# A change to a kernel

A Trainium2 kernel in Tile. Each change is traced through the code before it is run; then its result is given, and at the end why.

## The inputs

From the reference program:

~~~python
D_MODEL = 1024
BATCH = 1
SEQ = 512
DEPTH = 2
N_HEADS_A = 4
HEAD_DIM_A = 128
WIDTH_A = N_HEADS_A * HEAD_DIM_A
CONV_A = 4
CHUNK = 64
SSM_WIDTH = 512
SSM_GROUP = 16
N_GROUPS = SSM_WIDTH // SSM_GROUP
SSM_STATE = 64
D_IN_AB = 4 * WIDTH_A + 2 * N_HEADS_A + SSM_WIDTH
D_MIX_AB = WIDTH_A + SSM_WIDTH
POOL_WINDOWS = (2, 4, 8, 16)
POOL_GROUP = D_MODEL // len(POOL_WINDOWS)
MEM_LEN = 256
N_HEADS_X = 4
HEAD_DIM_X = D_MODEL // N_HEADS_X
D_FF = 2816
CONV_FFN = 3
RMS_EPS = 1e-6
N_EVEN = (DEPTH + 1) // 2
N_ODD = DEPTH // 2
kernel_name = "hybrid_deltanet_s5_pool_decoder"
~~~

The reference program's inputs, by name, type and shape:

~~~text
x: float32 [1, 512, 1024]
mem: float32 [1, 256, 1024]
norm_mix_g: float32 [2, 1024]
norm_xa_g: float32 [2, 1024]
norm_ffn_g: float32 [2, 1024]
norm_mem_g: float32 [1024]
norm_final_g: float32 [1024]
w_in_ab: float32 [1, 1024, 2568]
conv_qkv_a: float32 [1, 4, 1536]
a_log_a: float32 [1, 4]
dt_bias_a: float32 [1, 4]
onorm_g_a: float32 [1, 128]
ssm_lambda_re: float32 [1, 32, 64]
ssm_lambda_im: float32 [1, 32, 64]
ssm_b_re: float32 [1, 32, 64, 16]
ssm_b_im: float32 [1, 32, 64, 16]
ssm_c_re: float32 [1, 32, 16, 64]
ssm_c_im: float32 [1, 32, 16, 64]
ssm_d: float32 [1, 32, 16]
ssm_log_dt: float32 [1, 32]
w_glu_b: float32 [1, 512, 512]
b_glu_b: float32 [1, 512]
w_out_ab: float32 [1, 1024, 1024]
pool_w: float32 [1, 4, 256, 256]
pool_scale: float32 [1, 1024]
xa_wq: float32 [2, 1024, 1024]
xa_wkv: float32 [2, 1024, 2048]
xa_wo: float32 [2, 1024, 1024]
ffn_w_up: float32 [2, 1024, 5632]
ffn_conv: float32 [2, 3, 5632]
ffn_w_down: float32 [2, 2816, 1024]
~~~

## The kernel

This version passes the check below. Parts that the changes do not touch are left out, as marked.

~~~python
import math
from contextlib import ExitStack
import numpy as np
import concourse.bass as bass
import concourse.bacc as bacc
import concourse.tile as tile
from concourse import mybir
from concourse.bass_utils import run_bass_kernel_spmd
from concourse.masks import make_identity
F32 = mybir.dt.float32
F32R = mybir.dt.float32r
I32 = mybir.dt.int32
# ... lines 13 to 18 left out
MEM = 256
# ... lines 20 to 23 left out
EPS = 1e-6
# ... lines 25 to 32 left out
    SMALL[_n] = (_c, _w)
    _c += _w
NSMALL = _c
class Net:
    def __init__(self, tc, A, ctx):
        self.tc, self.nc, self.A = tc, tc.nc, A
        nc = self.nc
# ... lines 40 to 46 stand in the diff
        self.rp = P("rp", 2)
# ... lines 48 to 53 stand in the diff
        nc.scalar.dma_start(self.small, A["small"])
        self.ident = self.cp.tile([128, 128], F32, name="ident")
        make_identity(nc, self.ident)
        self.ones = self.cp.tile([128, 128], F32, name="ones")
        nc.gpsimd.memset(self.ones, 1.0)
    def sm(self, name, i=0, n=1):
        o, w = SMALL[name]
        return self.small[:, o + i : o + i + n]
    def nm(self, s):
        self.n += 1
        return f"{s}_{self.n}"
# ... lines 65 to 71 stand in the diff
    def _prep(self, i):
        nc = self.nc
        src = self.units[i]
        n = src.shape[1]
        raw = self.wp.tile([128, n], F32, tag="raw", bufs=3, name=self.nm("raw"))
        nc.sync.dma_start(raw, src)
        H = self.wp.tile([128, n], F32R, tag="wh", bufs=4, name=self.nm("wh"))
        L = self.wp.tile([128, n], F32R, tag="wl", bufs=4, name=self.nm("wl"))
        nc.scalar.copy(H, raw)
        nc.vector.tensor_tensor(L, raw, H.bitcast(F32), ALU.subtract)
# ... lines 82 to 92 left out
        mm(ps, wh, xh, start=start, stop=False)
        mm(ps, wh, xl, start=False, stop=False)
        mm(ps, wl, xh, start=False, stop=stop)
    def split_from(self, src, s="hl", shape=(128, T)):
        H = self.t(F32R, s + "h", shape)
        L = self.t(F32R, s + "l", shape)
        self.nc.scalar.copy(H, src)
        self.nc.vector.tensor_tensor(L, src, H.bitcast(F32), ALU.subtract)
        return H, L
    def rsqrt(self, v, n, s="rs"):
        nc = self.nc
        y = self.tiny(n, s)
        t = self.tiny(n, s + "t")
        hv = self.tiny(n, s + "v")
        nc.vector.tensor_scalar(y.bitcast(I32), v.bitcast(I32), 1, None, ALU.logical_shift_right)
        nc.vector.tensor_scalar(y.bitcast(I32), y.bitcast(I32), -1.0, float(0x5F3759DF), ALU.mult, ALU.add)
        nc.vector.tensor_scalar_mul(hv, v, -0.5)
        for _ in range(3):
            nc.vector.tensor_mul(t, y, y)
            nc.vector.tensor_mul(t, t, hv)
            nc.vector.scalar_tensor_tensor(y, t, 1.5, y, ALU.add, ALU.mult)
        return y
    def norm_begin(self, gname, gi, n=T):
        return dict(g=gname, gi=gi, n=n, hl=[], acc=None, cnt=0, last=None)
    def norm_tile(self, N, x, split=True, hl=None):
# ... lines 118 to 121 left out
        if split:
            g = self.sm(N["g"], N["gi"] * KT + k)
            H, L = hl or (self.t(F32R, "xh", (128, n)), self.t(F32R, "xl", (128, n)))
            nc.scalar.activation(H, x, AF.Copy, scale=g)
            nc.vector.scalar_tensor_tensor(L, x, g, H.bitcast(F32), ALU.mult, ALU.subtract)
            N["hl"].append((H, L))
# ... lines 128 to 137 left out
    def norm_end(self, N, eps=EPS, div=D):
        nc = self.nc
        nt = N["n"] // 128
        ps = self.psum("ss")
        for c in range(nt):
            nc.tensor.matmul(ps[:, c : c + 1], N["acc"][:, c * 128 : (c + 1) * 128], self.ones[:, 0:1], start=True, stop=True)
        v = self.tiny(nt, "ms")
        nc.vector.tensor_scalar(v, ps[:, :nt], 1.0 / div, eps, ALU.mult, ALU.add)
        N["r"] = self.rsqrt(v, nt)
        return N["r"]
    def row(self, r, cols, s="rB", sb=True):
        nc = self.nc
        ps = self.psum("row")
        for j, c in enumerate(cols):
            nc.tensor.matmul(ps[:, j * 128 : (j + 1) * 128], r[:, c : c + 1].to_broadcast([128, 128]), self.ident, start=True, stop=True)
# ... lines 153 to 156 left out
        nc.scalar.copy(B, ps[:, :n])
        return B
    def sel_const(self):
        self.sel = self.cp.tile([128, 32], F32R, name="sel")
        self.nc.vector.memset(self.sel.bitcast(F32), 0.0)
        for i in range(3):
            p = slice(32 * i, 32 * i + 32)
            self.nc.scalar.copy(self.sel[p, :], self.ident[p, p])
    def rows3(self, r, n):
        nc = self.nc
        v = nc.vector
        R = self.rp.tile([128, 128], F32, tag="R3", name=self.nm("R3"))
        v.memset(R, 0.0)
        t = self.tiny(n, "r3")
        part = lambda i: R[:, 32 * i : 32 * i + n]
        v.tensor_copy(part(0).bitcast(F32R), r)
        v.tensor_tensor(t, r, part(0), ALU.subtract)
        v.tensor_copy(part(1).bitcast(F32R), t)
        v.tensor_tensor(part(2).bitcast(F32R), t, part(1), ALU.subtract)
        ps = self.psum("R3")
        nc.tensor.transpose(ps[:, :128], R, self.ident)
        RT = self.rp.tile([128, 128], F32R, tag="RT", name=self.nm("RT"))
        nc.scalar.copy(RT, ps[:, :128])
        return RT
    def rowr(self, RT, cols):
        ps = self.psum("row")
        for j, c in enumerate(cols):
            self.nc.tensor.matmul(ps[:, j * 128 : (j + 1) * 128], self.sel[:, c : c + 1].to_broadcast([128, 128]), RT, start=True, stop=True)
        return ps
    def kv(self, out):
        nc = self.nc
        N = self.norm_begin("g_mem", 0, MEM)
        for q in range(2):
            H4, L4 = (self.zp.tile([128, 4, MEM], F32R, tag="z", name=self.nm("mz")) for _ in range(2))
# ... lines 191 to 197 left out
        r = rB = None
        for m in range(KT):
            w = self.w()
            ps = self.psum("kp")
            for k in range(KT):
                sl = slice(k * 128, (k + 1) * 128)
                self.mm3(ps[:, :MEM], (w[0][:, sl], w[1][:, sl]), N["hl"][k], k == 0, k == KT - 1)
                if k == 3 or (k == 7 and m != 1):
                    yield
# ... lines 207 to 211 left out
            if m == 1:
                rB = self.row(r, (0, 1))
# ... lines 214 to 216 left out
            for mm, pp in todo:
                if mm % 2 == 0:
                    tmp, H2, L2 = (self.t(d, q, (128, 2, MEM)) for d, q in ((F32, "kt"), (F32R, "kh"), (F32R, "kl")))
                e = mm % 2
                nc.vector.tensor_tensor(tmp[:, e, :], pp[:, :MEM], rB, ALU.mult)
                nc.scalar.copy(H2[:, e, :], tmp[:, e, :])
                nc.vector.tensor_tensor(L2[:, e, :], tmp[:, e, :], H2[:, e, :].bitcast(F32), ALU.subtract)
                ks.append((H2[:, e, :], L2[:, e, :]))
            if m == 1:
                yield
        for nb in range(2):
            pss = [self.psum("vp") for _ in range(2)]
            for q in range(4):
                w = self.w()
                for kk in range(2):
# ... lines 232 to 237 left out
                    if k < 7:
                        yield
            for mt in range(2):
                H = self.t(F32R, "vh")
                L = self.t(F32R, "vl")
                nc.scalar.activation(H, pss[mt], AF.Copy, scale=r[:, mt : mt + 1])
                nc.vector.scalar_tensor_tensor(L, pss[mt], r[:, mt : mt + 1], H.bitcast(F32), ALU.mult, ALU.subtract)
                vs.append((H, L))
            yield
    def attention(self, x, N, kv, after):
# ... lines 248 to 259 left out
        def S(h):
# ... lines 261 to 281 left out
            for c in range(4):
                pp = ptok[h][c // 2][:, c % 2, :]
# ... lines 284 to 316 left out
    def proj_residual(self, x, hl, after, lead, stages):
# ... lines 318 to 338 left out
        for m in range(lead, KT):
            part(m, 0, n)
            yield
    def ffn(self, l, x, N, after):
        nc = self.nc
        rB = None
        hid = []
        def up(j, half):
            return self.proj_ps(N)
        def taps(j, half, ps):
            h = self.t(F32, "h")
            nc.vector.tensor_tensor(h, ps, rB, ALU.mult)
# ... lines 351 to 353 left out
            nc.scalar.activation(a, h, AF.Copy, scale=cw(2))
            nc.vector.scalar_tensor_tensor(a[:, 1:], h[:, : T - 1], cw(1), a[:, 1:], ALU.mult, ALU.add)
            nc.vector.scalar_tensor_tensor(a[:, 2:], h[:, : T - 2], cw(0), a[:, 2:], ALU.mult, ALU.add)
            if half == 0:
                nc.scalar.activation(a, a, AF.Silu)
            return a
        def join(g, v):
            nc.vector.tensor_tensor(g, g, v, ALU.mult)
            hid.append(self.split_from(g, "f"))
        for gi, (j0, j1) in enumerate(GROUPS):
            hid.clear()
            for j in range(j0, j1):
                p0 = up(j, 0)
                if rB is None:
                    r = self.norm_end(N)
                    p1 = up(j, 1)
                    rB = self.row(r, range(4))
# ... lines 371 to 379 left out
    def pool_mixer(self, x, N, bg):
        nc = self.nc
        ws = [self.w(), self.w()]
        def mm(m):
            gi, e = m // 2, m % 2
            w = ws[gi // 2]
            ps = self.psum("pl")
# ... lines 387 to 392 left out
        self.run(bg, 3)
        rB = self.row(r, range(4))
        order = (0, 1, 6, 7, 4, 5, 2, 3)
        for m in order:
# ... lines 397 to 401 left out
            nc.vector.tensor_tensor(z, pss[m], rB, ALU.mult)
            cur, sh = z, 1
            while sh < win:
# ... lines 405 to 407 left out
                nc.scalar.copy(s[:, :sh], cur[:, :sh])
# ... lines 409 to 411 left out
            nc.vector.scalar_tensor_tensor(d, cur, 1.0 / win, z, ALU.mult, ALU.subtract)
            nc.vector.scalar_tensor_tensor(x[m], d, self.sm("pool_scale", m), x[m], ALU.mult, ALU.add)
            self.run(bg, 2)
    def run(self, bg, n=None):
        while n is None or n > 0:
            if next(bg, bg) is bg:
                return
            if n is not None:
                n -= 1
# ... lines 421 to 427 left out
    def final(self, x, N, out):
        nc = self.nc
        rB = self.row(self.norm_end(N), range(4))
        for m in range(KT):
            o = self.t(F32, "fo")
            nc.vector.scalar_tensor_tensor(o, x[m], self.sm("g_final", m), rB, ALU.mult, ALU.mult)
            nc.sync.dma_start(out[m], o)
    def exp_tiny(self, x, n, em1=False):
        nc = self.nc
        v = nc.vector
        xc, k, r, p = (self.tiny(n, s) for s in ("ex", "ek", "er", "ep"))
        v.tensor_scalar(xc, x, -87.0, 87.0, ALU.max, ALU.min)
        v.tensor_scalar(k, xc, 1.4426950408889634, 12582912.0, ALU.mult, ALU.add)
        v.tensor_scalar(k, k, 12582912.0, None, ALU.subtract)
        v.scalar_tensor_tensor(r, k, -0.693359375, xc, ALU.mult, ALU.add)
        v.scalar_tensor_tensor(r, k, 2.12194440e-4, r, ALU.mult, ALU.add)
        v.tensor_scalar_mul(p, r, 1.0 / 5040)
        for c in (720.0, 120.0, 24.0, 6.0, 2.0, 1.0):
            v.scalar_tensor_tensor(p, p, 1.0 / c, r, ALU.add, ALU.mult)
        v.tensor_scalar(xc.bitcast(I32), k, 127.0, 8388608.0, ALU.add, ALU.mult)
        o = self.tiny(n, "eo")
        if em1:
            v.tensor_mul(o, p, xc)
            v.scalar_tensor_tensor(o, xc, -1.0, o, ALU.add, ALU.add)
        else:
            v.scalar_tensor_tensor(o, p, 1.0, xc, ALU.add, ALU.mult)
        return o
    def log1p_tiny(self, e, n):
        v = self.nc.vector
        s, z, p = (self.tiny(n, q) for q in ("ls", "lz", "lp"))
# ... lines 458 to 467 left out
    def dn_consts(self):
        nc = self.nc
        self.triu = self.cp.tile([128, 128], F32, name="triu")
        nc.gpsimd.memset(self.triu, 1.0)
        nc.gpsimd.affine_select(self.triu, self.triu, pattern=[[1, 128]], base=0, channel_multiplier=-1, compare_op=ALU.is_ge, fill=0.0)
# ... lines 473 to 477 left out
    def proj_ps(self, N):
        w = self.w()
        ps = self.psum("in")
        for k in range(KT):
            sl = slice(k * 128, (k + 1) * 128)
            self.mm3(ps, (w[0][:, sl], w[1][:, sl]), N["hl"][k], k == 0, k == KT - 1)
        return ps
    def scaled(self, ps, rB, s):
        h = self.t(F32, s)
        self.nc.vector.tensor_tensor(h, ps, rB, ALU.mult)
        return h
    def proj_in(self, N, rB, s):
        return self.scaled(self.proj_ps(N), rB, s), rB
    def conv_silu(self, h, ci):
        nc = self.nc
        a = self.t(F32, "cv")
        cw = lambda i: self.sm("conv", ci * 4 + i)
        nc.scalar.activation(a, h, AF.Copy, scale=cw(3))
        for sh in (1, 2, 3):
            nc.vector.scalar_tensor_tensor(a[:, sh:], h[:, : T - sh], cw(3 - sh), a[:, sh:], ALU.mult, ALU.add)
        nc.scalar.activation(a, a, AF.Silu)
        return a
    def sumsq(self, tiles, s):
        nc = self.nc
        ps = self.psum(s)
        for h, x in enumerate(tiles):
            sq = self.t(F32, "sq")
            nc.scalar.activation(sq, x, AF.Square)
            for c in range(4):
                nc.tensor.matmul(ps[:, h * 4 + c : h * 4 + c + 1], sq[:, c * 128 : (c + 1) * 128], self.ones[:, 0:1], start=True, stop=True)
        return ps
    def mixer0(self, N, kv_out):
        nc = self.nc
        v = nc.vector
        CS = [slice(c * 128, (c + 1) * 128) for c in range(4)]
        b3 = lambda t: t.rearrange("p (c s) -> p c s", c=4)
        wba = self.mp.tile([128, KT, 8], F32, name="wba")
        nc.scalar.dma_start(wba, self.A["wba"].rearrange("p (k c) -> p k c", c=8))
        wb = self.zp.tile([128, KT, 128], F32R, tag="z", name="wb")
# ... lines 517 to 522 stand in the diff
        rB = self.row(r, range(4))
        kT = [self.conv_silu(self.scaled(kps[h], rB, "k"), 4 + h) for h in range(2)]
        psb = self.psum("ba")
        for k in range(KT):
            for i in range(2):
# ... lines 528 to 535 stand in the diff
        bt = self.tiny(32, "bt").rearrange("p (c j) -> p c j", c=4)
        v.tensor_copy(bt, psb[:, :, 32:40])
        v.tensor_tensor(bt, bt, psb[:, :, 0:8], ALU.add)
        ba = self.mp.tile([128, 32], F32, name="ba")
        v.tensor_tensor(ba.rearrange("p (j c) -> p c j", c=4), bt, r.rearrange("p (c o) -> p c o", o=1).to_broadcast([128, 4, 8]), ALU.mult)
        z = self.tiny(16, "z")
        for h in range(4):
            v.tensor_scalar(z[:, h * 4 : h * 4 + 4], ba[:, 16 + h * 4 : 20 + h * 4], self.sm("dt_bias", h), None, ALU.add)
        ein = self.tiny(36, "ein")
        v.tensor_scalar_mul(ein[:, 0:16], ba[:, 0:16], -1.0)
        na = self.tiny(16, "na")
        v.tensor_scalar_mul(na, z, -1.0)
        v.tensor_tensor(ein[:, 16:32], z, na, ALU.min)
        v.tensor_copy(ein[:, 32:36], self.sm("a_log", 0, 4))
        eo = self.exp_tiny(ein, 36)
        beta = self.mp.tile([128, 16], F32, name="beta")
        v.tensor_scalar(beta, eo[:, 0:16], 1.0, None, ALU.add)
        v.reciprocal(beta, beta)
        lp = self.log1p_tiny(eo[:, 16:32], 16)
# ... lines 555 to 566 stand in the diff
        G3 = self.mp.tile([128, 48], F32, name="G3")
        v.tensor_copy(G3[:, 0:16], psg[:, 0:16])
# ... lines 569 to 591 stand in the diff
            d = self.t(F32, "dec")
            for c in range(4):
# ... lines 594 to 627 stand in the diff
            Kb.append(kb)
            v.tensor_tensor(kb, kh, ps, ALU.mult)
        def amat(h):
            ps = self.psum("At")
            for c in range(4):
                nc.tensor.matmul(ps[:, CS[c]], KhT[h][:, CS[c]], Kb[h][:, CS[c]], start=True, stop=True)
            a = self.t(F32, "At")
            v.tensor_tensor(a, ps, decT[h], ALU.mult)
            At.append(a)
            for b in range(4):
                o = Zin[32 * b : 32 * b + 32, :, 4 * h : 4 * h + 4]
                i = b3(a)[32 * b : 32 * b + 32, :, 32 * b : 32 * b + 32]
                nc.scalar.copy(o.rearrange("p t c -> p c t"), i)
# ... lines 641 to 746 stand in the diff
                E = self.t(F32, "E")
                nc.gpsimd.tensor_tensor(b3(E), b3(At[h]), self.mk[:, lev : lev + 1, :].to_broadcast([128, 4, 128]), ALU.mult)
                ps = self.psum("Y")
                for c in range(4):
                    nc.tensor.matmul(ps[:, CS[c]], E[:, CS[c]], Xl[h][:, CS[c]], start=True, stop=True)
                Y = self.t(F32, "Y")
                nc.scalar.copy(Y, ps)
                Ys.append(Y)
            return Ys
        def Xstage(lev, Ys):
            for h in range(4):
                p2 = self.psum("Xu")
                for c in range(4):
                    nc.tensor.matmul(p2[:, CS[c]], Ys[h][:, CS[c]], Xu[h][:, CS[c]], start=True, stop=True)
                if lev == 0:
                    p1 = self.psum("Xl")
                    for c in range(4):
# ... lines 764 to 778 stand in the diff
            for c in range(4):
                nc.tensor.matmul(ps[:, CS[c]], Xu[h][:, CS[c]], bV[h][:, CS[c]], start=True, stop=True)
            a = self.t(F32, "U")
            nc.scalar.copy(a, ps)
            U.append(a)
            ps = self.psum("W")
            for c in range(4):
                nc.tensor.matmul(ps[:, CS[c]], Kbg[h][:, CS[c]], Xu[h][:, CS[c]], start=True, stop=True)
# ... lines 787 to 794 stand in the diff
            if c:
                self.run(bg, 1)
                pw = self.psum("wS")
                for h in range(4):
                    nc.tensor.matmul(pw[:, CS[h]], WT[h][:, CS[c]], S[:, CS[h]], start=True, stop=True)
                vn = self.t(F32, "vn")
                for h in range(4):
                    v.tensor_tensor(vn[:, CS[h]], U[h][:, CS[c]], pw[:, CS[h]], ALU.subtract)
                vns = [vn[:, CS[h]] for h in range(4)]
            else:
                vns = [U[h][:, CS[0]] for h in range(4)]
            self.run(bg, 1)
            if c < 3:
                pS = self.psum("S")
                for h in range(4):
                    nc.tensor.matmul(pS[:, CS[h]], Kbar[h][:, CS[c]], vns[h], start=True, stop=True)
# ... lines 811 to 813 left out
                else:
                    for h in range(4):
                        hc = 4 * h + c
                        v.scalar_tensor_tensor(Sn[:, CS[h]], S[:, CS[h]], eGL[:, hc : hc + 1], pS[:, CS[h]], ALU.mult, ALU.add)
            po = self.psum("o")
            for h in range(4):
                if c:
                    nc.tensor.matmul(po[:, CS[h]], S[:, CS[h]], qg[h][:, CS[c]], start=True, stop=False)
                nc.tensor.matmul(po[:, CS[h]], vns[h], QK[h][:, CS[c]], start=c == 0, stop=True)
# ... lines 823 to 831 stand in the diff
        m2 = self.tiny(16, "m2")
        v.tensor_mul(m2, c_, c_)
        v.tensor_tensor(m2, m2, pso[:, :16], ALU.mult)
# ... lines 835 to 841 stand in the diff
            ps = self.rowr(Ro, range(4 * h, 4 * h + 4))
            a = self.t(F32, "ya")
            v.scalar_tensor_tensor(a, oT[h], self.sm("onorm"), gs[h], ALU.mult, ALU.mult)
# ... lines 845 to 859 stand in the diff
        y = lambda s, n=16: self.tiny(n, s)
        j4 = lambda t: t.rearrange("p (j k) -> p j k", k=4)
        one = lambda t, k: j4(t)[:, :, k : k + 1].rearrange("p j o -> p (j o)")
        kv = self.cp.tile([128, 4], F32, name="kvec")
        for k in range(4):
            nc.gpsimd.memset(kv[:, k : k + 1], float(k + 1))
        kb = kv.rearrange("p (o k) -> p o k", o=1).to_broadcast([128, 16, 4])
        jb = lambda t: t.rearrange("p (j o) -> p j o", o=1).to_broadcast([128, 16, 4])
        dt = self.exp_tiny(self.sm("log_dt", 0, 16), 16)
# ... lines 869 to 872 left out
        em1 = self.exp_tiny(X4, 64, em1=True)
# ... lines 874 to 876 left out
        v.tensor_scalar(k, k, 12582912.0, None, ALU.subtract)
# ... lines 878 to 896 left out
        self.lp = lp = self.mp.tile([128, 3, 16, 5], F32, name="lp")
# ... lines 898 to 902 left out
        self.m4 = self.mp.tile([128, 16], F32, name="m4")
        v.tensor_scalar(self.m4, one(em1, 3), 1.0, None, ALU.add)
        rot = self.mp.tile([128, 2, 16], F32, name="rot")
# ... lines 906 to 932 left out
        self.bs = self.mp.tile([128, 2, 16, 4], F32, name="bs")
# ... lines 934 to 937 left out
        r16 = self.mp.tile([128, 2, 16], F32, name="r16s")
        q15 = lambda i: self.rQ[:, i, :, 15:16].rearrange("p j o -> p (j o)")
        g = nc.gpsimd
        ta, tb = (self.mp.tile([128, 16], F32, name=q) for q in ("r16a", "r16b"))
        g.tensor_tensor(ta, q15(0), rot[:, 0, :], ALU.mult)
        g.tensor_tensor(tb, q15(1), rot[:, 1, :], ALU.mult)
        g.tensor_tensor(r16[:, 0, :], ta, tb, ALU.subtract)
        g.tensor_tensor(ta, q15(0), rot[:, 1, :], ALU.mult)
# ... lines 946 to 951 stand in the diff
        tmp = self.mp.tile([128, 2, 16, n // 2], F32, name=s + "t")
        g.memset(T_[:, 0, :, 0:1], 1.0)
        g.memset(T_[:, 1, :, 0:1], 0.0)
        g.tensor_copy(T_[:, :, :, 1:2], r.rearrange("p q (j o) -> p q j o", o=1))
        m = 2
        while m < n:
            for o, cnt, base, mul in ((m, 1, m // 2, m // 2), (m + 1, m - 1, 1, m)):
                sh = [128, 16, cnt]
                A_, B_ = (T_[:, q, :, mul : mul + 1].to_broadcast(sh) for q in range(2))
                c_, s_ = (T_[:, q, :, base : base + cnt] for q in range(2))
                co, so = (T_[:, q, :, o : o + cnt] for q in range(2))
                t0, t1 = (tmp[:, q, :, :cnt] for q in range(2))
# ... lines 964 to 967 left out
                g.tensor_tensor(co, co, t0, ALU.subtract)
# ... lines 969 to 971 left out
    def ssm_weights(self, ut):
# ... lines 973 to 978 left out
        Bc = lambda q: bcz[:, q, :].rearrange("p (j o c) -> p j o c", j=4, o=1).to_broadcast(S4)
        Sc = lambda t: t.rearrange("p j (l o) -> p j l o", o=1).to_broadcast(S4)
        v4 = lambda t: t.rearrange("p (j l c) -> p j l c", j=4, l=4)
        def combo(out, a, sa, b, sb, sub):
            t = self.t(F32, "sw")
            g.tensor_tensor(out, a, sa, ALU.mult)
            g.tensor_tensor(v4(t), b, sb, ALU.mult)
            g.tensor_tensor(out, out, v4(t), ALU.subtract if sub else ALU.add)
        br, bi = Sc(self.bs[:, 0, js, :]), Sc(self.bs[:, 1, js, :])
# ... lines 988 to 995 stand in the diff
        g.tensor_tensor(v4(t), Bc(3), l_r, ALU.mult)
        g.tensor_tensor(cim[:, :, 1:5, :], Bc(2), l_n, ALU.mult)
        g.tensor_tensor(cim[:, :, 1:5, :], cim[:, :, 1:5, :], v4(t), ALU.subtract)
        z3 = lambda q: bcz[:, q, :].rearrange("p (j o c) -> p j o c", j=4, o=1)
        nc.scalar.copy(cre[:, :, 0:1, :], z3(2))
        nc.scalar.activation(cim[:, :, 0:1, :], z3(3), AF.Copy, scale=-1.0)
# ... lines 1002 to 1004 left out
        Pa = lambda q: self.rP[:, q, js, :].rearrange("p j (a o) -> p j a o", o=1).to_broadcast(S8)
        Qb = lambda q: self.rQ[:, q, js, :].rearrange("p j (o b) -> p j o b", o=1).to_broadcast(S8)
# ... lines 1007 to 1009 left out
        g.tensor_tensor(ct, ct, tt, ALU.subtract)
# ... lines 1011 to 1016 left out
        for src in (wr, wi):
            o = self.t(F32, "rep")
            nc.scalar.copy(v4(o), v4(src)[:, :, 3:4, :].to_broadcast(S4))
            rep.append(o)
        return dict(wr=wr, wi=wi, rep=rep, cre=cre, cim=cim, ct=ct, st=st)
    def ssm_stationary(self, W):
        nc = self.nc
        g = nc.gpsimd
        wr, wi, rep, cre, cim = (W[k] for k in ("wr", "wi", "rep", "cre", "cim"))
        w1 = []
        for src in (wr, wi):
            ps = self.psum("w1")
            for j in range(4):
                nc.tensor.transpose(ps[:, j * 128 : j * 128 + 128], src[:, j * 128 : j * 128 + 128], self.ident)
            o = self.t(F32, "w1")
            nc.scalar.copy(o, ps)
            w1.append(o)
        ps = self.psum("w3")
        for j in range(4):
            for q, (b, c) in enumerate(((rep[0], cre), (rep[1], cim))):
                nc.tensor.matmul(ps[:, j * 128 : j * 128 + 128], b[:, j * 128 : j * 128 + 128], c[:, j, 0:4, :], start=q == 0, stop=q == 1)
        w3 = self.t(F32, "w3", (128, 4, 128))
        g.memset(w3, 0.0)
        p3 = ps.rearrange("p (j c) -> p j c", j=4)
        for tau in range(4):
            r = slice(tau * 32, tau * 32 + 32)
            nc.scalar.copy(w3[r, :, tau * 32 :], p3[r, :, : 128 - tau * 32])
        W.update(w1=w1, w3=w3)
    def ssm_u(self, N, ut, rBp):
        nc = self.nc
        ps = self.proj_ps(N)
        U = self.t(F32, "su", (128, 4, 128))
        p4 = ps.rearrange("p (n q) -> p q n", q=4)
        for j in range(4):
            for tau in range(4):
                nc.scalar.copy(U[tau * 32 : tau * 32 + 32, j, :], p4[j * 32 : j * 32 + 32, tau, :])
        nc.vector.tensor_tensor(U, U, rBp.rearrange("p (o n) -> p o n", o=1).to_broadcast([128, 4, 128]), ALU.mult)
        return U
    def ssm_scan(self, ut, U, W):
        nc = self.nc
        v, g = nc.vector, nc.gpsimd
        ct, st = W["ct"], W["st"]
        f = lambda t: t.rearrange("p j n -> p (j n)")
        pv = []
        for q in range(2):
            ps = self.psum("V", (128, 4, 128))
            for j in range(4):
                nc.tensor.matmul(ps[:, j, :], W["w1"][q][:, j * 128 : j * 128 + 128], U[:, j, :], start=True, stop=True)
            pv.append(ps)
        S3 = (128, 4, 128)
        zr, zi, t0, t1 = (self.t(F32, "sz", S3) for _ in range(4))
        v.tensor_tensor(zr, pv[0], ct, ALU.mult)
        v.tensor_tensor(t0, pv[1], st, ALU.mult)
        v.tensor_tensor(zi, pv[1], ct, ALU.mult)
        v.tensor_tensor(t1, pv[0], st, ALU.mult)
        g.tensor_tensor(zr, zr, t0, ALU.add)
        g.tensor_tensor(zi, zi, t1, ALU.subtract)
        for j in range(4):
            m4 = self.m4[:, ut * 4 + j : ut * 4 + j + 1].to_broadcast([128, 128])
            v.tensor_tensor_scan(t0[:, j, :], m4, zr[:, j, :], 0.0, ALU.mult, ALU.add)
            v.tensor_tensor_scan(t1[:, j, :], m4, zi[:, j, :], 0.0, ALU.mult, ALU.add)
        xr, xi = zr, zi
        xr, xi = self.t(F32, "sx", S3), self.t(F32, "sx", S3)
        a, b = self.t(F32, "sa", S3), self.t(F32, "sb", S3)
        L = lambda t: t[:, :, 0:127]
        R = lambda t: t[:, :, 1:128]
        g.memset(xr[:, :, 0:1], 0.0)
        g.memset(xi[:, :, 0:1], 0.0)
        v.tensor_tensor(R(xr), L(t0), L(ct), ALU.mult)
        g.tensor_tensor(R(a), L(t1), L(st), ALU.mult)
        v.tensor_tensor(R(xi), L(t1), L(ct), ALU.mult)
        g.tensor_tensor(R(b), L(t0), L(st), ALU.mult)
        v.tensor_tensor(R(xr), R(xr), R(a), ALU.subtract)
        v.tensor_tensor(R(xi), R(xi), R(b), ALU.add)
        W.update(xr=xr, xi=xi)
    def ssm_out(self, ut, U, W):
        nc = self.nc
        v = nc.vector
        S3 = (128, 4, 128)
        xr, xi = W["xr"], W["xi"]
        py = self.psum("sy", S3)
        for j in range(4):
            nc.tensor.matmul(py[:, j, :], W["cre"][:, j, 1:5, :], xr[:, j, :], start=True, stop=False)
            nc.tensor.matmul(py[:, j, :], W["cim"][:, j, 1:5, :], xi[:, j, :], start=False, stop=False)
            nc.tensor.matmul(py[:, j, :], W["w3"][:, j, :], U[:, j, :], start=False, stop=True)
        Y = self.t(F32, "sY", S3)
        for j in range(4):
            d = self.sm("ssm_d", ut * 4 + j)
            v.scalar_tensor_tensor(Y[:, j, :], U[:, j, :], d, py[:, j, :], ALU.mult, ALU.add)
        o = self.t(F32, "sg")
        o4 = o.rearrange("p (n q) -> p q n", q=4)
        for j in range(4):
            for tau in range(4):
                nc.scalar.activation(o4[j * 32 : j * 32 + 32, tau, :], Y[tau * 32 : tau * 32 + 32, j, :], AF.Gelu_apprx_tanh)
        return o
    def glu(self, ys):
        nc = self.nc
        hl = [self.split_from(y, "gl") for y in ys]
        out = []
        for m in range(4):
            if m % 2 == 0:
                w = self.w()
            ps = self.psum("glu")
# ... lines 1120 to 1124 left out
            nc.vector.tensor_tensor(s, s, ys[m], ALU.mult)
            out.append(s)
        return out
def trunk(tc, A, out, ctx):
# ... lines 1129 to 1131 left out
    U = n.units
# ... lines 1133 to 1143 left out
    def load_x(N=None):
        x = []
        for k in range(KT):
            t = n.t(F32, "x")
            nc.sync.dma_start(t, A["xT"][k])
            x.append(t)
# ... lines 1150 to 1152 left out
    n.mp = ctx.enter_context(tc.tile_pool(name="mp", bufs=1))
# ... lines 1154 to 1156 left out
    with tc.tile_pool(name="mix", bufs=1) as n.pp:
        N = n.norm_begin("g_mix", 0)
# ... lines 1159 to 1161 left out
        kv = []
        ya, ys = n.mixer0(N, kv)
        yb = n.glu(ys)
        hl = [n.split_from(y, "mx") for y in ya + yb]
        x = load_x()
        N = n.norm_begin("g_xa", 0)
        for _ in n.proj_residual(x, hl, lambda m: n.norm_tile(N, x[m]), 3, (4, 6, 7, 8)):
            pass
    if True:
        for l in range(2):
            if l == 1:
                N = n.norm_begin("g_xa", 1)
                kv = []
                bg = n.kv(kv)
# ... lines 1176 to 1199 left out
    for nme, src in (("g_mix", "norm_mix_g"), ("g_xa", "norm_xa_g"), ("g_ffn", "norm_ffn_g"), ("g_mem", "norm_mem_g"), ("g_final", "norm_final_g")):
# ... lines 1201 to 1249 left out
~~~

## The check

Each version is built for the chip and then run in the instruction-level simulator with its race detector on. The run must end, and the outputs must be finite and agree with the reference within bounds. A version can fail by a data race, a semaphore race, a deadlock, NaN or inf, wrong values, a read of memory that it has not written, or a refusal by the build. The simulator fills memory that was never written with NaN and refuses most reads of bytes that still belong to an earlier tile. Tile gives a tile its slot at its first write; tiles of one tag take their slots in the order in which the code first writes them, while other ready work may be reordered; a deadlock over slots is found when the kernel is built. The race detector takes semaphore waits and drains, with what follows from them, as order. Queue order serves between TensorE's matmuls and transposes, except in the row-tile case below; on another engine it does not order a compute instruction's write after an earlier compute instruction's read, whatever the distance. It also counts as data races, when nothing orders them, two engines on one PSUM bank and 32-partition quadrant, reads included; two matmuls from different row tiles of one tiling mode into one bank and quadrant; and two Pool instructions in which different Q7 cores both read or both write the same 16 partitions, the cores being counted from each operand's start partition. A wait on an engine's compute instruction covers its earlier compute instructions. Most reads of SBUF or PSUM bytes last written under another tensor's name are refused, padding included.

## Change 1, to the kernel above

~~~diff
--- before.py
+++ after.py
@@ -40,7 +40,7 @@
         P = lambda name, bufs, **k: ctx.enter_context(tc.tile_pool(name=name, bufs=bufs, **k))
         self.cp = P("cp", 1)
         self.wp = P("wp", 1)
-        self.ap_ = P("ap", 60)
+        self.ap_ = P("ap", 57)
         self.sc = None
         self.tp = P("tp", 8)
         self.zp = P("zp", 4)
@@ -48,6 +48,7 @@
         self.ps = P("ps", 8, space=bass.MemoryType.PSUM)
         self.n = 0
         self.units = []
+        self.tset = "n"
         self.prepped = {}
         self.ui = 0
         self.small = self.cp.tile([128, NSMALL], F32, name="small")
@@ -65,7 +66,7 @@
     def t(self, dt=F32, s="t", shape=(128, T)):
         return self.ap_.tile(list(shape), dt, tag="a", name=self.nm(s))
     def tiny(self, n, s="y", dt=F32):
-        return self.tp.tile([128, n], dt, tag=f"n{n}", name=self.nm(s))
+        return self.tp.tile([128, n], dt, tag=f"{self.tset}{n}", name=self.nm(s))
     def psum(self, s="ps", shape=(128, 512)):
         return self.ps.tile(list(shape), F32, tag="ps", name=self.nm(s))
     LOOK = 2
@@ -517,6 +518,7 @@
         nc.gpsimd.memset(wb.bitcast(F32), 0.0)
         nc.scalar.copy(wb[:, :, 0:8], wba)
         v.tensor_tensor(wb[:, :, 32:40], wba, wb[:, :, 0:8].bitcast(F32), ALU.subtract)
+        bg = self.kv(kv_out)
         kps = [self.proj_ps(N)]
         r = self.norm_end(N)
         kps.append(self.proj_ps(N))
@@ -528,8 +530,7 @@
                 nc.tensor.matmul(psb, wb[:, k, :], N["hl"][k][i], start=k + i == 0, stop=k == KT - 1 and i == 1)
         bf = self.t(F32, "bf")
         nc.scalar.copy(bf, psb)
-        for h in (2, 3):
-            kT.append(self.conv_silu(self.scaled(self.proj_ps(N), rB, "k"), 4 + h))
+        kT.append(self.conv_silu(self.scaled(self.proj_ps(N), rB, "k"), 6))
         psb = self.psum("bt", (128, 4, 128))
         for c in range(4):
             nc.tensor.transpose(psb[:, c, :], bf[:, CS[c]], self.ident)
@@ -555,12 +556,20 @@
         g = self.tiny(16, "g")
         v.scalar_tensor_tensor(g, z, 0.0, lp, ALU.max, ALU.add)
         v.scalar_tensor_tensor(g.rearrange("p (h c) -> p h c", c=4), g.rearrange("p (h c) -> p h c", c=4), -1.0, eo[:, 32:36].rearrange("p (h o) -> p h o", o=1).to_broadcast([128, 4, 4]), ALU.mult, ALU.mult)
-        self.ssm_params()
+        kT.append(self.conv_silu(self.scaled(self.proj_ps(N), rB, "k"), 7))
         rBp = self.mp.tile([128, 128], F32, name="rBp")
         for tau in range(4):
             p = slice(tau * 32, tau * 32 + 32)
             nc.scalar.copy(rBp[p, :], rB.rearrange("p (n q) -> p q n", q=4)[p, tau, :])
-        us = [self.ssm_u(N, 0, rBp), self.ssm_u(N, 1, rBp)]
+        self.ssm_params()
+        us = [self.ssm_u(N, 0, rBp)]
+        ps = self.sumsq(kT, "ssk")
+        va = self.tiny(16, "ssk")
+        v.tensor_scalar(va, ps[:, :16], EPS, None, ALU.add)
+        rkG = self.mp.tile([128, 32], F32, name="rkG")
+        rk = rkG[:, 0:16]
+        v.tensor_copy(rk, self.rsqrt(va, 16))
+        us.append(self.ssm_u(N, 1, rBp))
         psg = self.psum("G")
         nc.tensor.matmul(psg[:, 0:16], self.triu, g, start=True, stop=True)
         nc.tensor.matmul(psg[:, 16:32], self.ones, g, start=True, stop=True)
@@ -569,23 +578,17 @@
         v.tensor_copy(G3[:, 32:48], psg[:, 16:32])
         v.tensor_tensor(G3[:, 16:32], G3[:, 32:48], G3[:, 0:16], ALU.subtract)
         G = G3[:, 0:16]
-        e3 = self.exp_tiny(G3, 48)
-        eG3 = self.mp.tile([128, 48], F32, name="eG3")
-        v.tensor_copy(eG3, e3)
-        eG, eGL = eG3[:, 0:16], eG3[:, 32:48]
-        ps = self.sumsq(kT, "ssk")
-        va = self.tiny(16, "ssk")
-        v.tensor_scalar(va, ps[:, :16], EPS, None, ALU.add)
-        rkG = self.mp.tile([128, 32], F32, name="rkG")
-        rk = rkG[:, 0:16]
-        v.tensor_copy(rk, self.rsqrt(va, 16))
-        v.tensor_copy(rkG[:, 16:32], eG)
-        us.append(self.ssm_u(N, 2, rBp))
         Gb = self.mp.tile([128, 32], F32, name="Gb")
         v.tensor_copy(Gb[:, 0:16], G)
         v.tensor_copy(Gb[:, 16:32], beta)
+        us.append(self.ssm_u(N, 2, rBp))
         RG = self.rows3(Gb, 32)
+        eG3 = self.mp.tile([128, 48], F32, name="eG3")
+        v.tensor_copy(eG3, self.exp_tiny(G3, 48))
+        eG, eGL = eG3[:, 0:16], eG3[:, 32:48]
+        v.tensor_copy(rkG[:, 16:32], eG)
         us.append(self.ssm_u(N, 3, rBp))
+        Rk = self.rows3(rkG, 32)
         decT = []
         for h in range(4):
             ps = self.rowr(RG, range(4 * h, 4 * h + 4))
@@ -594,34 +597,30 @@
                 v.tensor_scalar(d[:, CS[c]], ps[:, CS[c]], G[:, 4 * h + c : 4 * h + c + 1], 0.0, ALU.subtract, ALU.min)
             nc.scalar.activation(d, d, AF.Exp)
             decT.append(d)
-        sw = {0: self.ssm_weights(0)}
         bV, vT = [], []
         def vtr(h):
             ps = self.psum("vt")
             for c in range(4):
                 nc.tensor.transpose(ps[:, CS[c]], vT[h][:, CS[c]], self.ident)
-            x1 = self.t(F32, "bv")
+            x1 = vT[h]
             for c in range(4):
                 hc = 4 * h + c
                 nc.scalar.activation(x1[:, CS[c]], ps[:, CS[c]], AF.Copy, scale=beta[:, hc : hc + 1])
             bV.append(x1)
         def vproj(h):
             vT.append(self.conv_silu(self.scaled(self.proj_ps(N), rB, "v"), 8 + h))
-        vproj(0)
-        Rk = self.rows3(rkG, 32)
         sK = self.mp.tile([128, 16], F32, name="sK")
         sKb = self.mp.tile([128, 16], F32, name="sKb")
-        v.tensor_mul(sKb, rk, eG3[:, 16:32])
-        v.tensor_mul(sK, rk, beta)
-        v.tensor_mul(sK, sK, eG)
+        v.tensor_copy(sKb, eG3[:, 16:32])
+        v.tensor_mul(sK, beta, eG)
         KhT, At, Kbg, Kbar = [], [], [], []
         Zin = self.zp.tile([128, 32, 32], F32, tag="z", name=self.nm("Zin"))
         nc.gpsimd.memset(Zin, 0.0)
         Kb = []
         def khat(h):
             ps = self.rowr(Rk, range(4 * h, 4 * h + 4))
-            kh = self.t(F32, "kh")
-            v.tensor_tensor(kh, kT[h], ps, ALU.mult)
+            kh = kT[h]
+            v.tensor_tensor(kh, kh, ps, ALU.mult)
             KhT.append(kh)
             ps = self.rowr(RG, range(16 + 4 * h, 20 + 4 * h))
             kb = self.t(F32, "kb")
@@ -641,106 +640,119 @@
         def ktok(h):
             ps = self.psum("kt")
             for c in range(4):
-                nc.tensor.transpose(ps[:, CS[c]], kT[h][:, CS[c]], self.ident)
+                nc.tensor.transpose(ps[:, CS[c]], KhT[h][:, CS[c]], self.ident)
             x1 = self.t(F32, "kbg")
             x2 = self.t(F32, "kbar")
             for c in range(4):
                 hc = 4 * h + c
-                v.tensor_scalar_mul(x1[:, CS[c]], ps[:, CS[c]], sK[:, hc : hc + 1])
+                nc.scalar.activation(x1[:, CS[c]], ps[:, CS[c]], AF.Copy, scale=sK[:, hc : hc + 1])
                 nc.scalar.activation(x2[:, CS[c]], ps[:, CS[c]], AF.Copy, scale=sKb[:, hc : hc + 1])
             Kbg.append(x1)
             Kbar.append(x2)
+        def invert():
+            Zt = self.zp.tile([128, 32, 32], F32, tag="z", name=self.nm("Zt"))
+            v.transpose(Zt.rearrange("p t s -> p (t s)"), Zin.rearrange("p t m -> p (t m)"))
+            X = self.zp.tile([128, 32, 32], F32, tag="z", name=self.nm("X"))
+            nc.gpsimd.memset(X, 0.0)
+            nc.gpsimd.memset(X.rearrange("p t s -> p (t s)")[:, ::33], 1.0)
+            tmp = self.zp.tile([128, 1024], F32, tag="z", name=self.nm("Xt"))
+            for s in range(31):
+                n, q = 31 - s, s + 1
+                tv = tmp[:, : n * q].rearrange("p (a b) -> p a b", b=q)
+                v.tensor_tensor(tv, Zt[:, s + 1 :, s : s + 1].to_broadcast([128, n, q]), X[:, s : s + 1, 0:q].to_broadcast([128, n, q]), ALU.mult)
+                v.tensor_tensor(X[:, s + 1 :, 0:q], X[:, s + 1 :, 0:q], tv, ALU.subtract)
+                yield
+            yield
+            XT = tmp.rearrange("p (s t) -> p s t", s=32)
+            nc.scalar.copy(XT.rearrange("p s t -> p t s"), X)
+            v.transpose(Zin.rearrange("p t m -> p (t m)"), X.rearrange("p t s -> p (t s)"))
+            v.transpose(Zt.rearrange("p s m -> p (s m)"), XT.rearrange("p s t -> p (s t)"))
+            D_ = (Zin, Zt)
+            for h in range(4):
+                for lst, src, e in ((Xl, D_[1], 0), (Xu, D_[0], 1)):
+                    xx = self.t(F32, "X")
+                    nc.gpsimd.memset(xx, 0.0)
+                    for b in range(4):
+                        o = b3(xx)[32 * b : 32 * b + 32, :, 32 * b : 32 * b + 32]
+                        i = src[32 * b : 32 * b + 32, :, 4 * h : 4 * h + 4].rearrange("p j c -> p c j")
+                        if e:
+                            nc.scalar.copy(o, i)
+                        else:
+                            v.tensor_copy(o, i)
+                    lst.append(xx)
+        Xl, Xu = [], []
+        qT, QK, qg, gs = [], [], [], []
+        ssq = self.mp.tile([128, 16], F32, name="ssq")
+        def qproj(h):
+            qT.append(self.conv_silu(self.scaled(self.proj_ps(N), rB, "q"), h))
+        def qk(h):
+            ps = self.psum("qk")
+            for c in range(4):
+                nc.tensor.matmul(ps[:, CS[c]], KhT[h][:, CS[c]], qT[h][:, CS[c]], start=True, stop=True)
+            a = decT[h]
+            v.tensor_tensor(a, ps, a, ALU.mult)
+            QK.append(a)
+            psq = self.sumsq(qT[h : h + 1], "ssq")
+            v.tensor_scalar(ssq[:, 4 * h : 4 * h + 4], psq[:, :4], EPS, None, ALU.add)
+            ps = self.rowr(Rk, range(16 + 4 * h, 20 + 4 * h))
+            a = qT[h]
+            v.tensor_tensor(a, a, ps, ALU.mult)
+            qg.append(a)
+        def gproj(h):
+            a = self.scaled(self.proj_ps(N), rB, "gt")
+            nc.scalar.activation(a, a, AF.Silu)
+            gs.append(a)
+        sw, ys = {}, []
+        inv = invert()
+        vproj(0)
         khat(0)
         khat(1)
+        sw[0] = self.ssm_weights(0)
         vproj(1)
+        amat(0)
+        amat(1)
         khat(2)
         khat(3)
-        amat(0)
-        amat(1)
         vproj(2)
         amat(2)
         amat(3)
         for d in decT:
             nc.gpsimd.tensor_tensor(b3(d), b3(d), self.triu.rearrange("p (o s) -> p o s", o=1).to_broadcast([128, 4, 128]), ALU.mult)
-        ktok(0)
-        ktok(1)
-        Zt = self.zp.tile([128, 32, 32], F32, tag="z", name=self.nm("Zt"))
-        v.transpose(Zt.rearrange("p t s -> p (t s)"), Zin.rearrange("p t m -> p (t m)"))
-        X = self.zp.tile([128, 32, 32], F32, tag="z", name=self.nm("X"))
-        nc.gpsimd.memset(X, 0.0)
-        nc.gpsimd.memset(X.rearrange("p t s -> p (t s)")[:, ::33], 1.0)
-        tmp = self.zp.tile([128, 1024], F32, tag="z", name=self.nm("Xt"))
-        for s in range(31):
-            n, q = 31 - s, s + 1
-            tv = tmp[:, : n * q].rearrange("p (a b) -> p a b", b=q)
-            v.tensor_tensor(tv, Zt[:, s + 1 :, s : s + 1].to_broadcast([128, n, q]), X[:, s : s + 1, 0:q].to_broadcast([128, n, q]), ALU.mult)
-            v.tensor_tensor(X[:, s + 1 :, 0:q], X[:, s + 1 :, 0:q], tv, ALU.subtract)
-        XT = tmp.rearrange("p (s t) -> p s t", s=32)
-        nc.scalar.copy(XT.rearrange("p s t -> p t s"), X)
-        Du = Zin
-        v.transpose(Du.rearrange("p t m -> p (t m)"), X.rearrange("p t s -> p (t s)"))
-        Dl = Zt
-        v.transpose(Dl.rearrange("p s m -> p (s m)"), XT.rearrange("p s t -> p (s t)"))
+        self.run(inv, 4)
         vproj(3)
-        ktok(2)
-        ktok(3)
+        self.run(inv, 5)
+        qproj(0)
         vtr(0)
         vtr(1)
-        qT = []
-        def qproj(h):
-            qT.append(self.conv_silu(self.scaled(self.proj_ps(N), rB, "q"), h))
-        QK, qg = [], []
-        def qk(h):
-            ps = self.psum("qk")
-            for c in range(4):
-                nc.tensor.matmul(ps[:, CS[c]], KhT[h][:, CS[c]], qT[h][:, CS[c]], start=True, stop=True)
-            a = self.t(F32, "qk")
-            v.tensor_tensor(a, ps, decT[h], ALU.mult)
-            QK.append(a)
-            ps = self.rowr(Rk, range(16 + 4 * h, 20 + 4 * h))
-            a = self.t(F32, "qg")
-            v.tensor_tensor(a, qT[h], ps, ALU.mult)
-            qg.append(a)
-        qproj(0)
+        self.run(inv, 5)
+        qproj(1)
+        self.ssm_stationary(sw[0])
         vtr(2)
         vtr(3)
-        qproj(1)
-        self.ssm_stationary(sw[0])
+        self.run(inv, 5)
         qproj(2)
         qk(0)
         self.ssm_scan(0, us[0], sw[0])
+        self.run(inv, 5)
         sw[1] = self.ssm_weights(1)
         qproj(3)
         qk(1)
-        gs = []
-        def gproj(h):
-            a = self.scaled(self.proj_ps(N), rB, "gt")
-            nc.scalar.activation(a, a, AF.Silu)
-            gs.append(a)
+        self.run(inv, 5)
         gproj(0)
         qk(2)
+        ys.append(self.ssm_out(0, us[0], sw[0]))
+        self.run(inv, 3)
+        gproj(1)
         qk(3)
-        ys = [self.ssm_out(0, us[0], sw[0])]
-        psq = self.sumsq(qT, "ssq")
-        ssq = self.mp.tile([128, 16], F32, name="ssq")
-        v.tensor_scalar(ssq, psq[:, :16], EPS, None, ALU.add)
-        gproj(1)
         self.ssm_stationary(sw[1])
         gproj(2)
+        self.ssm_scan(1, us[1], sw[1])
+        sw[2] = self.ssm_weights(2)
         gproj(3)
-        Xl, Xu = [], []
+        self.run(inv)
         for h in range(4):
-            for lst, src, e in ((Xl, Dl, 0), (Xu, Du, 1)):
-                xx = self.t(F32, "X")
-                nc.gpsimd.memset(xx, 0.0)
-                for b in range(4):
-                    o = b3(xx)[32 * b : 32 * b + 32, :, 32 * b : 32 * b + 32]
-                    i = src[32 * b : 32 * b + 32, :, 4 * h : 4 * h + 4].rearrange("p j c -> p c j")
-                    if e:
-                        nc.scalar.copy(o, i)
-                    else:
-                        v.tensor_copy(o, i)
-                lst.append(xx)
+            ktok(h)
+        ys.append(self.ssm_out(1, us[1], sw[1]))
         def Ystage(lev):
             Ys = []
             for h in range(4):
@@ -764,15 +776,14 @@
                         nc.tensor.matmul(p1[:, CS[c]], Xu[h][:, CS[c]], Ys[h][:, CS[c]], start=True, stop=True)
                     v.tensor_tensor(Xl[h], Xl[h], p1, ALU.subtract)
                 v.tensor_tensor(Xu[h], Xu[h], p2, ALU.subtract)
-        bg = self.kv(kv_out)
         Ys = Ystage(0)
-        self.ssm_scan(1, us[1], sw[1])
+        self.run(bg, 1)
         Xstage(0, Ys)
-        self.run(bg, 2)
+        self.run(bg, 1)
         Ys = Ystage(1)
-        self.run(bg, 2)
+        self.run(bg, 1)
         Xstage(1, Ys)
-        self.run(bg, 2)
+        self.run(bg, 1)
         U, WT = [], []
         for h in range(4):
             ps = self.psum("U")
@@ -787,8 +798,8 @@
             a = self.t(F32, "W")
             nc.scalar.copy(a, ps)
             WT.append(a)
-        sw[2] = self.ssm_weights(2)
-        ys.append(self.ssm_out(1, us[1], sw[1]))
+        self.ssm_stationary(sw[2])
+        sw[3] = self.ssm_weights(3)
         oT = [self.t(F32, "oT") for _ in range(4)]
         S = None
         for c in range(4):
@@ -823,9 +834,7 @@
             for h in range(4):
                 nc.scalar.copy(oT[h][:, CS[c]], po[:, CS[h]])
             S = Sn if c < 3 else S
-        self.ssm_stationary(sw[2])
         self.ssm_scan(2, us[2], sw[2])
-        sw[3] = self.ssm_weights(3)
         pso = self.sumsq(oT, "sso")
         c_ = self.rsqrt(ssq, 16)
         v.tensor_scalar_mul(c_, c_, 128.0 ** -0.5)
@@ -835,7 +844,9 @@
         v.tensor_scalar(m2, m2, 1.0 / 128, EPS, ALU.mult, ALU.add)
         ro = self.rsqrt(m2, 16)
         v.tensor_mul(ro, ro, c_)
-        self.run(bg, 6)
+        self.run(bg, 3)
+        self.ssm_stationary(sw[3])
+        self.run(bg, 3)
         Ro = self.rows3(ro, 16)
         ya = []
         for h in range(4):
@@ -845,15 +856,13 @@
             v.tensor_tensor(a, a, ps, ALU.mult)
             ya.append(a)
         ys.append(self.ssm_out(2, us[2], sw[2]))
-        self.run(bg, 6)
-        self.ssm_stationary(sw[3])
+        self.ssm_scan(3, us[3], sw[3])
         self.run(bg, 4)
-        self.ssm_scan(3, us[3], sw[3])
-        self.run(bg, 6)
         ys.append(self.ssm_out(3, us[3], sw[3]))
         self.run(bg)
         return ya, ys
     def ssm_params(self):
+        self.tset = "q"
         nc = self.nc
         v = nc.vector
         lr, li = self.sm("lam_re", 0, 16), self.sm("lam_im", 0, 16)
@@ -946,6 +955,7 @@
         g.tensor_tensor(tb, q15(1), rot[:, 0, :], ALU.mult)
         g.tensor_tensor(r16[:, 1, :], ta, tb, ALU.add)
         self.rP = self.rot_powers(r16, 8, "rP")
+        self.tset = "n"
     def rot_powers(self, r, n, s):
         g = self.nc.gpsimd
         T_ = self.mp.tile([128, 2, 16, n], F32, name=s)
@@ -988,8 +998,8 @@
         wr, wi = self.t(F32, "wbr"), self.t(F32, "wbi")
         combo(v4(wr), Bc(0), br, Bc(1), bi, True)
         combo(v4(wi), Bc(0), bi, Bc(1), br, False)
-        cre = self.pp.tile([128, 4, 5, 32], F32, tag="cre", bufs=1, name=self.nm("cre"))
-        cim = self.pp.tile([128, 4, 5, 32], F32, tag="cim", bufs=1, name=self.nm("cim"))
+        cre = self.pp.tile([128, 4, 5, 32], F32, tag="cre", bufs=2, name=self.nm("cre"))
+        cim = self.pp.tile([128, 4, 5, 32], F32, tag="cim", bufs=2, name=self.nm("cim"))
         l_r, l_i, l_n = (Sc(self.lp[:, q, js, 1:5]) for q in range(3))
         combo(cre[:, :, 1:5, :], Bc(2), l_r, Bc(3), l_i, True)
         t = self.t(F32, "swn")
~~~

### Trace

1. Hunks in order.
- `ap_` goes from 60 to 57 slots, each 2048 B per partition.
- `self.tset` is added and the `tiny` tag becomes `f"{self.tset}{n}"`. `ssm_params` sets "q" on entry and "n" at its end.
- `bg = self.kv(kv_out)` moves up to just before `kps`.
- The fourth k projection moves to just before `rBp`. `ssm_params` moves after `rBp`.
- The k norm (`rkG`) moves between `ssm_u` 0 and 1. `Gb`, `RG`, `eG3` and `Rk` are reordered around `ssm_u` 2 and 3.
- `vtr` writes into `vT[h]`, `khat` into `kT[h]`, `qk` into `decT[h]` and `qT[h]`. `sK` and `sKb` lose the factor `rk`, and `ktok` transposes `KhT`.
- The inversion becomes the generator `invert` on tag "z". `ssq` is filled four columns at a time.
- The SSM stages and `run(bg, ...)` calls move. `cre` and `cim` go to `bufs=2`.

2. Weight order. Each `self.w()` takes the next unit, so the projection order matters. Old: k0..k3, u0..u3, v0..v3, q0..q3, g0..g3, kv. New: k0, k1, k2, then k3 before `ssm_u(N, 0, ...)`, u1, u2, u3, `vproj(0..3)`, `qproj(0..3)`, `gproj(0..3)`. The body of `kv` starts only at the first `self.run(bg, 1)`, after `gproj(3)`. Creating a generator executes none of it. The sequence is identical.

3. Algebra. `KhT = kT * rk`, so transposed `KhT` times `sK = beta * eG` equals the old `k * rk * beta * eG`. For `Kbar`, `sKb = eG3[:, 16:32]` gives `k * rk * exp(GL - G)`, as before. `sumsq(kT, "ssk")` stands before any `khat`, so it reads raw k. `kT` has all four entries by then. Values agree.

4. In-place writes.
- `vtr` issues four transposes of `vT[h]` into `ps` before the first activation writes `x1 = vT[h]`. Tile tracks that WAR.
- `qk`: the matmul reads `qT[h]`, `sumsq(qT[h : h + 1])` squares it, then `v.tensor_tensor(a, a, ps, ALU.mult)` scales it. With a one-element list, h is 0 inside `sumsq`, so columns 0..3 are written and `psq[:, :4]` reads exactly those. They land in `ssq[:, 4h:4h+4]`; h = 0..3 covers 16 columns before `rsqrt(ssq, 16)`.
- Does `qk` spoil `decT` for `amat`? All four `amat` calls precede the triu loop, which precedes `qk(0)`. The old order also had unmasked decay in `amat` and masked decay in `qk`.

5. The row tiles. `Rk = self.rows3(rkG, 32)` needs both halves: `rk` is copied after `rsqrt`, and `rkG[:, 16:32]` is copied from `eG` just before. `RG` needs `Gb`, written two statements earlier. `RT` in `rp` has 2 slots: `RG` and `Rk` are live, and `Ro` comes after the last uses in `khat(3)` and `qk(3)`. No third tile is needed early.

6. The generator. The loop yields at s = 0..30, 31 times, plus one extra yield, 32 in all. The calls before the final run take 4+5+5+5+5+5+3 = 32, so `self.run(inv)` executes the tail. At s=0, n=31 and q=1 give 31 elements; at s=15, 16*16 = 256; at s=30, 1*31. All fit 1024. The first `run(inv, 4)` follows `amat(3)`, so `Zin` is whole. `Xl` and `Xu` are bound before the first run. `XT` is fully written by the scalar copy of `X` before its transpose reads it. `D_[1]` is `Zt` for `Xl` and `D_[0]` is `Zin` for `Xu`, as before.

7. Tag "z", 4 slots: `Zin`, `Zt`, `X`, `tmp` fill them. `wb` ends at the ba matmuls. `kv` wants four "z" tiles, at `run(bg, 1)` after `Ystage(0)`; the inversion tail is done by then. The slots suffice.

8. Do 57 "a" slots suffice? Live tiles:
- After `decT`: hl 16, rB 1 (assuming its unprinted allocation uses "a"), kT 4, us 4, decT 4 = 29.
- After `amat(3)`: + vT 3, At 4, sw0 6 (wr, wi, ct, st, rep 2) = 42.
- Before `ssm_scan(0)`: v3, q0..q2 give 46; stationary adds 3 and frees 4, giving 45. The scan adds zr, zi, t0, t1 = 49; w1 and the z pair are then dead when sx, sa, sb come: 45 - 2 + 6 = 49.
- `ssm_out(0)`: weights(1), q3 and g0 give 51, plus 2 = 53.
- `ssm_scan(1)`: base 49, peak 53, leaving 47 (16+1+4+4+4+4+4+3+3+1+3).

9. Continuing. `ssm_weights(2)` adds 6 = 53, plus a temporary or two, and `gproj(3)` makes 54. hl and rB then die: 37. X adds 8, then ktok adds 8 while `KhT` drops 4: 49. `ssm_out(1)` peaks at 51 and leaves 46. `Ystage(0)` adds 4 plus an E, near 51, and the start of kv a few. In the chunk loop: QK, Kbar, U, WT, qg, gs 24, us 2, ys 2, sw2 5, sw3 6, oT 4 = 43. At c=3, S and vn and about eight kv tiles give 53. Every printed count stays under 57; temporaries in the unprinted parts of `ssm_weights` and `kv` would have to exceed about two to four.

10. `cre` and `cim`: sw0 and sw1 overlap until `ssm_out(0)`, sw1 and sw2 until `ssm_out(1)`, sw2 and sw3 afterwards. Two slots cover each pair. The extra slot costs 2560 B twice, against 6144 B freed. Tag q16 costs 8*64 = 512 B; the 64-wide tag is mostly renamed. Any further q tags are small, but their widths are partly unprinted, and a full total cannot be formed.

11. `tiny` lifetimes. `g` (n16) is now held over `va` and the rsqrt trio, four more n16 tiles, of 8 slots; log1p's temporaries are dead. `ssm_params` no longer shares this ring. Values surviving it (`lp`, `m4`, `bs`, `rP`, `rQ`) are kept as attributes; those whose allocation is printed live in `mp`.

12. SSM order: stationary precedes scan, and scan precedes out, for each of 0..3. `ssm_weights(3)` now precedes `ssm_scan(2)`; its ct and st are apparently ordinary tiles, though their allocation is not printed. PSUM: kv holds one or two of 8 banks across yields, and the loop needs at most a few more.

13. Engine rules. `ktok` now uses ScalarE to read fp32 PSUM with a [P,1] scale in SBUF, which is legal. The in-place VectorE ops have one PSUM input each.

14. Weighing: no printed line leads to a failure. The riskiest change is the cut to 57 slots with `ssm_weights(2)` before `gproj(3)`, counted at about 54 to 55; it is relieved by the in-place `x1 = vT[h]`, `kh = kT[h]`, `a = decT[h]` and `a = qT[h]`. The riskiest new access is the write over `qT[h]`, closed by `psq = self.sumsq(qT[h : h + 1], "ssq")` standing before it. The forecast is a pass, with the slot or space budget as the remaining doubt.

Verdict before the run: it passes the check (chance of passing: 79 in 100).

### Result

The version passed the check.

## Why change 1 passed

A near version deadlocked:

~~~text
DeadlockException: Deadlock detected!
Tile tt_341_1899 (needed by I-1901, InstTensorTensor from kernel.py::1023) is waiting for a slot of tag 'a' of pool 'ap' (bufs=57); all of that tag's slots are held by At_205_1202, At_207_1213, At_223_1291, At_225_1302, bv_281_1595, bv_283_1605, bv_291_1664, bv_293_1674, ct_262_1498, ct_338_1893, cv_246_1438, cv_273_1555, cv_289_1653, cv_299_1722, dec_165_1029, dec_167_1040, gt_318_1823, kbar_237_1371, kbar_240_1386, kbar_249_1450, kbar_252_1465, kbg_236_1370, kbg_239_1385, kbg_248_1449, kbg_251_1464, qg_303_1740, qg_322_1838, qk_301_1733, qk_320_1831, rB_53_312, st_263_1499, st_339_1894, su_1 [cut]
[cut]
~~~

From that version to this one (the hunks that bear on the fault; 6 others are left out):

~~~diff
--- before.py
+++ after.py
@@ -683,4 +683,5 @@
         Xl, Xu = [], []
         qT, QK, qg, gs = [], [], [], []
+        ssq = self.mp.tile([128, 16], F32, name="ssq")
         def qproj(h):
             qT.append(self.conv_silu(self.scaled(self.proj_ps(N), rB, "q"), h))
@@ -689,10 +690,12 @@
             for c in range(4):
                 nc.tensor.matmul(ps[:, CS[c]], KhT[h][:, CS[c]], qT[h][:, CS[c]], start=True, stop=True)
-            a = self.t(F32, "qk")
-            v.tensor_tensor(a, ps, decT[h], ALU.mult)
+            a = decT[h]
+            v.tensor_tensor(a, ps, a, ALU.mult)
             QK.append(a)
+            psq = self.sumsq(qT[h : h + 1], "ssq")
+            v.tensor_scalar(ssq[:, 4 * h : 4 * h + 4], psq[:, :4], EPS, None, ALU.add)
             ps = self.rowr(Rk, range(16 + 4 * h, 20 + 4 * h))
-            a = self.t(F32, "qg")
-            v.tensor_tensor(a, qT[h], ps, ALU.mult)
+            a = qT[h]
+            v.tensor_tensor(a, a, ps, ALU.mult)
             qg.append(a)
         def gproj(h):
@@ -718,39 +721,37 @@
         self.run(inv, 4)
         vproj(3)
-        ktok(0)
-        ktok(1)
         self.run(inv, 5)
         qproj(0)
-        ktok(2)
-        ktok(3)
-        sw[1] = self.ssm_weights(1)
+        vtr(0)
+        vtr(1)
         self.run(inv, 5)
         qproj(1)
         self.ssm_stationary(sw[0])
-        vtr(0)
-        vtr(1)
-        self.run(inv, 5)
-        qproj(2)
         vtr(2)
         vtr(3)
         self.run(inv, 5)
-        qproj(3)
+        qproj(2)
         qk(0)
         self.ssm_scan(0, us[0], sw[0])
         self.run(inv, 5)
+        sw[1] = self.ssm_weights(1)
+        qproj(3)
+        qk(1)
+        self.run(inv, 5)
         gproj(0)
-        qk(1)
+        qk(2)
+        ys.append(self.ssm_out(0, us[0], sw[0]))
+        self.run(inv, 3)
+        gproj(1)
+        qk(3)
         self.ssm_stationary(sw[1])
+        gproj(2)
+        self.ssm_scan(1, us[1], sw[1])
         sw[2] = self.ssm_weights(2)
+        gproj(3)
         self.run(inv)
-        gproj(1)
-        qk(2)
-        qk(3)
-        ys.append(self.ssm_out(0, us[0], sw[0]))
-        gproj(2)
-        psq = self.sumsq(qT, "ssq")
-        ssq = self.mp.tile([128, 16], F32, name="ssq")
-        v.tensor_scalar(ssq, psq[:, :16], EPS, None, ALU.add)
-        gproj(3)
+        for h in range(4):
+            ktok(h)
+        ys.append(self.ssm_out(1, us[1], sw[1]))
         def Ystage(lev):
             Ys = []
@@ -798,5 +799,4 @@
             nc.scalar.copy(a, ps)
             WT.append(a)
-        ys.append(self.ssm_out(1, us[1], sw[1]))
         self.ssm_stationary(sw[2])
         sw[3] = self.ssm_weights(3)
~~~

The place where the near version stopped is tag `a` in `sw[2] = self.ssm_weights(2)`. Tile's rule, as the check states it, is that tiles of one tag are first written, and so take their slots, in code order, and a deadlock over slots is found when the kernel is built.

In the near version, `tt_341_1899` finds all 57 slots held. The printed names include eight `kbg`/`kbar` tiles, because `ktok` ran early. They also include four `cv` tiles which, by their numbering, are the q tiles kept for the later `self.sumsq(qT, "ssq")`, while `qg_303` and `qg_322` sit beside them. `qk(2)`, `qk(3)` and `ssm_out(0)`, which would release tiles, come later and allocate from the same tag.

The passing order puts `ktok` after `self.run(inv)`. It sums each q inside `qk` and reuses it with `a = qT[h]`, and it runs `ssm_out(0)` before `ssm_weights(2)`. The recount there is 47 tiles, then 53 with the six from the weights, plus temporaries.

The early `ssm_out(0)` also frees one of the two `cre`/`cim` slots. The near version asked for a third pair before that call. This likely added to the cycle, but the message is cut and names only `a`.

On a chip. No chip run of this version is shown, and a pass in the simulator leaves that open.

The trace in hindsight. The deciding steps are 8 and 9, with step 10 for `cre`/`cim` and step 4 for the overwrite of `qT[h]`. The recounts hold: 29, 42, 46, 45, 49, 53, 47, then 54 after `gproj(3)`, 49 after `ktok`, and 46 after `ssm_out(1)`. The generator calls sum to 32. Steps 8, 9, 10 and 12 rested partly on left-out lines, among them the temporaries of `ssm_weights`, the tiles inside `kv`, some tiny widths, and where `ct` and `st` are allocated. The pass settles the slot and space doubts for this build, without giving the true peak.

To carry over. When a change reorders stages that share one Tile tag and cuts its slots, count the live tiles at each allocation. Check that, where all of that tag's slots are held, the calls releasing them do not themselves need later slots of that tag.
